# A change to a kernel

A Trainium2 kernel in raw Bass. Each change is traced through the code before it is run; then its result is given, and at the end why.

## The inputs

From the reference program:

~~~python
D_MODEL = 1024
BATCH = 1
SEQ = 512
DEPTH = 2
DEC_BATCH = 8
DEC_SEQ = 8
PAST_LEN = 1024
PAGE_SIZE = 128
N_A = DEPTH // 2
N_B = DEPTH - N_A
DN_HEADS = 6
DN_DK = 128
DN_DV = 128
DN_CONV = 4
DN_CHUNK = 64
DN_QKV = DN_HEADS * (2 * DN_DK + DN_DV)
DN_WIDTH = DN_HEADS * DN_DV
SB_HEADS = 12
SB_DH = 64
SB_WIDTH = SB_HEADS * SB_DH
SB_BIAS_INIT = -9.0
Q_BLOCK = 128
N_MEM = 256
MEM_HEADS = 4
MEM_DH = 64
MEM_WIDTH = MEM_HEADS * MEM_DH
D_FF = 2816
FFN_CONV = 3
EPS = 1e-6
A_DN_COLS = DN_QKV + DN_WIDTH + 2 * DN_HEADS
A_IN_COLS = A_DN_COLS + MEM_WIDTH
A_MIX = DN_WIDTH + MEM_WIDTH
B_IN_COLS = SB_WIDTH + MEM_WIDTH
B_MIX = SB_WIDTH + MEM_WIDTH
kernel_name = "yoco_deltanet_stickbreaking_decoder_step"
~~~

The reference program's inputs, by name, type and shape:

~~~text
x_prompt: float32 [1, 512, 1024]
x_sample: float32 [8, 8, 1024]
mem_prompt: float32 [1, 256, 1024]
cache_k: float32 [80, 128, 12, 64]
cache_v: float32 [80, 128, 12, 64]
page_table: int32 [8, 8]
cache_mem_k: float32 [2, 8, 256, 4, 64]
cache_mem_v: float32 [2, 8, 256, 4, 64]
state_dn: float32 [1, 8, 6, 128, 128]
state_dn_conv: float32 [1, 8, 3, 2304]
state_ffn_conv: float32 [2, 8, 2, 5632]
norm_mix_pre: float32 [2, 1024]
norm_mix_post: float32 [2, 1024]
norm_ffn_pre: float32 [2, 1024]
norm_ffn_post: float32 [2, 1024]
w_in_a: float32 [1, 1024, 3340]
w_out_a: float32 [1, 1024, 1024]
dn_conv_w: float32 [1, 4, 2304]
dn_a_log: float32 [1, 6]
dn_dt_bias: float32 [1, 6]
dn_o_gain: float32 [1, 128]
kv_norm: float32 [1024]
w_kv: float32 [1024, 1536]
w_in_b: float32 [1, 1024, 1024]
w_out_b: float32 [1, 1024, 1024]
sb_bias: float32 [1, 12]
mem_norm: float32 [2, 1024]
w_mem_kv: float32 [2, 1024, 512]
ffn_w_up: float32 [2, 1024, 5632]
ffn_conv_w: float32 [2, 3, 5632]
ffn_conv_b: float32 [2, 5632]
ffn_w_down: float32 [2, 2816, 1024]
~~~

## The kernel

This version passes the check below. Parts that the changes do not touch are left out, as marked.

~~~python
from contextlib import ExitStack
import numpy as np
import concourse.bass as bass
from concourse import mybir
from concourse.alu_op_type import AluOpType as ALU
ACT = mybir.ActivationFunctionType
F32 = mybir.dt.float32
F32R = mybir.dt.float32r
I32 = mybir.dt.int32
AX_X = mybir.AxisListType.X
P = 128
D_MODEL = 1024
KD = D_MODEL // P
SEQ = 512
DEC_B, DEC_T = 8, 8
NS = DEC_B * DEC_T
NT = SEQ + NS
# ... lines 18 to 20 left out
DN_TAPS, FF_TAPS = 4, 3
# ... lines 22 to 26 left out
PAGES = 8
NC = PAGES + 1
QC = 2 * DEC_T
ZW = PAGES * P + NS
# ... lines 31 to 42 left out
class Steps:
    def __init__(self, sem, names):
        self.sem, self.names, self.n, self.next = sem, names, len(names), 0
    def mark(self, name):
        assert self.names[self.next % self.n] == name, (name, self.names[self.next % self.n])
        self.next += 1
        return 1
    def at(self, name, turn=0):
        return (turn + 1) * self.n + self.names.index(name) + 1
    def skip(self, eng, turn, *names):
        for name in names:
            self.mark(name)
        before = self.at(names[0], turn) - 1
        if before:
            eng.wait_ge(self.sem, before)
        eng.sem_inc(self.sem, len(names))
SETS = 6
# ... lines 60 to 62 left out
def constants():
# ... lines 64 to 71 left out
    row, col = np.arange(P)[:, None, None], np.arange(NS)[None, None, :]
    batch = np.array([[2 * block_of(k, r // 32)[0] + r % 32 // 16 for k in range(SETS)] for r in range(P)])[:, :, None]
# ... lines 74 to 80 left out
UNITS = dict(UNIT_PLAN)
# ... lines 82 to 101 left out
def build(nc, d):
    with ExitStack() as ctx:
# ... lines 104 to 107 left out
        PB = ctx.enter_context(nc.psum_tensor("PB", [P, 8, 512], F32))
        hT = sb("hT", P, KD, NT)
        at = nc.sbuf_base
# ... lines 111 to 140 left out
        pages = sb("pages", 1, DEC_B * PAGES, dt=I32)
        ones, ident = common[:, 0:P], common[:, P:2 * P]
# ... lines 143 to 146 left out
        strict8 = pconst[:, P + SEQ:P + SEQ + SETS * NS]
        pick = pconst[:, P + SEQ + SETS * NS:P + SEQ + SETS * NS + 2 * SB_H].rearrange("p (k h) -> p k h", k=2)
        CSB = P + SEQ + SETS * NS + 2 * SB_H
# ... lines 150 to 242 left out
        mask4 = small[0:NS, 44:48]
        vmask = [a[0:NS, :, :].rearrange("p h n -> p (h n)")[:, 0:512].rearrange("p (b n) -> p b n", b=4)
# ... lines 245 to 248 left out
        def bank(b, rows=P, T=P):
            return PB[0:rows, b, 0:3 * P].rearrange("p (h n) -> p h n", h=3)[:, :, 0:T]
        def steps(prefix, table):
            return {e: Steps(sem(f"{prefix}_{e}"), names.split()) for e, names in table.items()}
        def dn_table(n, sample):
# ... lines 254 to 263 left out
            if sample:
                pe += "sv0 sv1 nt0 nt1 o0 o1 sa0 sb0 sa1 sb1 os0 os1 "
                pe += " ".join(f"sa{h} sb{h}" for h in range(2, DN_H))
            else:
                pe += "vn0 vn1 o0 o1 s0 s1 os0 os1"
# ... lines 269 to 287 left out
            return dict(pe=pe, act=act, dve=dve, pool=pool)
        dn_p = steps("dn", dn_table(LEVELS, False))
        dn_s = steps("dns", dn_table(LEVELS_S, True))
# ... lines 291 to 314 left out
        def act_rstd(act, dst, b, lo, n):
            return nc.scalar.activation(dst[:, lo:lo + n], PB[:, 4 + b, 0:n], ACT.Ln, bias=epsc, scale=1.0 / D_MODEL)
# ... lines 317 to 341 left out
        def act_mem_value(act, dst, bank_):
            for t in range(2):
                last = nc.scalar.activation(dst(t), PB[:, bank_, t * P:(t + 1) * P], ACT.Copy, scale=rcm[:, t:t + 1])
# ... lines 345 to 369 left out
        def act_scaled(act, name, k, m, dst, part=None):
            g = GAINS.index(name)
            for b in range(2) if part is None else (part,):
                last = nc.scalar.activation(dst[:, k, PART[b]], PB[:, 2 * b + m, 0:HALF], ACT.Copy, scale=gains[:, g, k:k + 1])
# ... lines 374 to 407 left out
        def act_x_of(act, name, c):
            _, h, _ = PLACE[name]
            nc.scalar.activation(h[:, c, :], hT[:, c, :], ACT.Copy,
# ... lines 411 to 425 left out
        def act_pre(act, name, after, b, c):
# ... lines 427 to 430 left out
            nc.scalar.activation(h[:, c, PART[b]], hT[:, c, PART[b]], ACT.Copy,
# ... lines 432 to 504 left out
        def act_hi(act, name, i, k, first=0):
# ... lines 506 to 509 left out
            nc.scalar.activation(wparts[:, 0, k, :], ring[:, k, :], ACT.Copy).then_inc(hi_ready, 1)
# ... lines 511 to 520 left out
        def act_xhi(act, name, ready, chunks=None):
            x, h, _ = PLACE[name]
            for c in chunks or range(dict(XSPLIT)[name]):
                ready(c)
                nc.scalar.activation(h[:, hi_at(name, c), :], x[:, c, :], ACT.Copy).then_inc(xhi, 1)
        def hi_at(name, c):
            return hi_row[c] if name.startswith("down") else c
        def x_lo(eng, ops, name, chunks=None):
            x, h, lo = PLACE[name]
            for c in chunks or range(dict(XSPLIT)[name]):
# ... lines 531 to 623 left out
        def pe_split(pe, name, pairs=None, end=None, between=None):
# ... lines 625 to 631 left out
            def turn_v(i, k, first=False):
# ... lines 633 to 635 left out
                for t in range(NCH + 1):
                    m = P if t < NCH else NS
                    last = nc.tensor.transpose(PB[0:m, 6 + t // NCH, t % NCH * P:(t % NCH + 1) * P],
                                               vstage[k][:, t * P:t * P + m], ident)
# ... lines 640 to 727 left out
        def act_conv(act):
            cb, u0, wts = conv_base["in_a"], UNIT0["in_a"], dnw
            with act.Fori(0, QKV // 2) as i:
                for k in range(2):
# ... lines 732 to 736 left out
                    nc.scalar.activation(acc[:, k, 0:SEQ], rawp[:, k, 0:SEQ], ACT.Copy, scale=w)
                    nc.scalar.activation(acc[:, k, SEQ:NT].rearrange("p (b t) -> p b t", b=DEC_B), raws[:, k, :, 0:DEC_T],
                                         ACT.Copy, scale=w).then_inc(tapped, 1)
# ... lines 740 to 747 left out
        def act_ffn(act, layer, ahead):
            name = f"up{layer}"
            u0, cb, wts = UNIT0[name], conv_base[name], ffw[:, layer, :, :]
            def turn(i):
                for k in range(2):
# ... lines 753 to 757 left out
                    nc.scalar.activation(acc[:, k, 0:SEQ], rawp[:, k, 0:SEQ], ACT.Copy, scale=w)
                    nc.scalar.activation(acc[:, k, SEQ:NT].rearrange("p (b t) -> p b t", b=DEC_B), raws[:, k, :, 0:DEC_T],
                                         ACT.Copy, scale=w).then_inc(tapped, 1)
                act.wait_ge(conv_done, 2 * i + (cb + 3))
                nc.scalar.activation(gate, acc[:, 0, :], ACT.Gelu_apprx_tanh,
                                     bias=scalar_of(wts, 2 * i, FF_TAPS)).then_inc(gated, 2)
# ... lines 764 to 855 left out
        TILES = [(P, 0, NCH), (NS, NCH, NCH + 1)]
        baP = PB[:, 6, 0:(NCH + 1) * 2 * DN_H].rearrange("p (t x) -> p t x", x=2 * DN_H)
        rcP = [PB[:, 7, t * P:(t + 1) * P] for t in range(NCH)] + [PB[:, 6, P:2 * P]]
        row_factor = [PB[:, 7, 0:NCH * P:P], PB[0:NS, 6, P:P + 1]]
# ... lines 860 to 868 left out
        def pe_turn_tokens(pe):
            pe.wait_ge(ba_out, 1)
            for t in range(NCH + 1):
                m = min(P, NT - t * P)
                nc.tensor.transpose(baP[0:m, t, :], ba_rows[:, t * P:t * P + m], ident[0:2 * DN_H, 0:2 * DN_H])
                last = nc.tensor.transpose(rcP[t][0:m, :], rstd_in[:, t * P:t * P + m], ident)
# ... lines 875 to 889 left out
        def act_tokens(act):
# ... lines 891 to 899 left out
            for m, a, b in TILES:
                last = nc.scalar.activation(tX[0:m, a:b, :], tX[0:m, a:b, :], ACT.Ln, bias=onec[0:m, :])
# ... lines 902 to 973 left out
        def dn_pe(pe, s, c, before, levels, T, sample):
# ... lines 975 to 1007 left out
            def kt(g):
                wait("act", f"eg{g}")
                for h in range(3):
                    last = nc.tensor.transpose(bank(6 + g, T, P)[:, h, :], kn[:, 3 * g + h, 0:T], ident)
                last.then_inc(S_, mark(f"kt{g}"))
            def vt(g):
                wait("pool", "vst")
                wait("dve", f"lb{g}")
                for h in range(3):
                    last = nc.tensor.transpose(bank(4 + g, T, P)[:, h, :], vst[:, 3 * g + h, 0:T], ident)
                last.then_inc(S_, mark(f"vt{g}"))
            def t0(g):
                wait("dve", f"tt0{g}")
                for h in range(3):
                    last = nc.tensor.transpose(bank(2 * g, T, T)[:, h, :], TT[0:T, 3 * g + h, 0:T], ident[0:T, 0:T])
                last.then_inc(S_, mark(f"t0{g}"))
            for step, g in ((kk, 0), (kq, 0), (kk, 1), (kt, 0), (kt, 1), (kq, 1), (vt, 0), (t0, 0), (vt, 1), (t0, 1)):
                step(g)
            for l in range(1, levels):
                if l > 1:
                    wait("pool", f"bt{l}")
                for g in G:
                    if l == 1:
                        wait("pool", f"bt1_{g}")
                        wait("act", f"t0{g}")
# ... lines 1033 to 1103 left out
            for g in G:
                wait("act", f"nt{g}")
                pe.wait_ge(mem_out, NCH + 4 + g)
                for h in range(3):
                    last = nc.tensor.transpose(bank(2 + g, T, P)[:, h, :], Tm[:, 3 * g + h, T:], ident)
                last.then_inc(S_, mark(f"nt{g}"))
            for g in G:
                wait("act", f"vn{g}")
                nc.tensor.matmul(bank(4 + g, P, T), ident, heads(Tm, g, P, T), start=True, stop=False)
# ... lines 1113 to 1129 left out
        def dn_act(act, s, c, before, levels, T, sample, cols):
# ... lines 1131 to 1140 left out
            for g in G:
                f = factors[:, :, 3 * g:3 * g + 3, 0:T]
                wait("pe", f"ss{g}")
                nc.scalar.activation(f, PB[:, 2 * g:2 * g + 2, 0:3 * P].rearrange("p a (h n) -> p a h n", h=3)[:, :, :, 0:T], ACT.Ln,
                                     bias=epsc).then_inc(S_, mark(f"l{g}"))
# ... lines 1146 to 1152 left out
            for g in G:
                wait("pe", f"t0{g}")
                nc.scalar.activation(heads(Tm, g, T, T), bank(2 * g, T, T), ACT.Copy).then_inc(S_, mark(f"t0{g}"))
            for l in range(1, levels):
                for g in G:
                    wait("pe", f"m{l}_{g}")
                    nc.scalar.activation(heads(M1, g, T, T), bank(g, T, T), ACT.Copy).then_inc(S_, mark(f"m{l}_{g}"))
            if not sample:
                for g in G:
                    wait("pe", f"wt{g}")
                    nc.scalar.activation(heads(WTn, g, P, T), bank(g, P, T), ACT.Copy, scale=-1.0).then_inc(S_, mark(f"wt{g}"))
                for g in G:
                    wait("pe", f"vn{g}")
                    nc.scalar.activation(heads(vnew, g, T, P), bank(2 + g, T, P), ACT.Copy).then_inc(S_, mark(f"vn{g}"))
            else:
                for g in G:
                    wait("pe", f"wt{g}")
                    nc.scalar.activation(qdec[:, 3 * g:3 * g + 3, T:], bank(g, P, T), ACT.Copy,
                                         scale=-1.0).then_inc(S_, mark(f"wt{g}"))
                for g in G:
                    wait("pe", f"sv{g}")
                    nc.scalar.activation(heads(Tm, g), bank(4 + g), ACT.Copy).then_inc(S_, mark(f"nt{g}"))
# ... lines 1175 to 1177 left out
                for g in G:
                    wait("pe", f"nt{g}")
                    nc.scalar.activation(heads(vnew, g, T, P), bank(2 + g, T, P), ACT.Copy).then_inc(S_, mark(f"vn{g}"))
# ... lines 1181 to 1183 left out
            for g in G:
                wait("pe", f"os{g}")
                nc.scalar.activation(heads(ro, g, P, T), bank(2 + g if sample else g, P, T), ACT.Ln, bias=epsc,
# ... lines 1187 to 1190 left out
        def dn_dve(dve, s, c, before, levels, T, sample, cols, out):
# ... lines 1192 to 1215 left out
            def tt0(g):
                wait("pool", f"bt0_{g}")
                nc.vector.tensor_tensor(heads(TT, g, T, T), ident[0:T, 0:T].unsqueeze(1).to_broadcast([T, 3, T]),
# ... lines 1219 to 1222 left out
            def at(g):
                wait("pe", f"kq{g}")
                nc.vector.tensor_tensor(heads(gamT, g, T, T), bank(2 * g + 1, T, T), heads(gamT, g, T, T), ALU.mult).then_inc(S_, mark(f"at{g}"))
# ... lines 1226 to 1289 left out
        def dn_pool(pool, s, c, before, levels, T, sample, vcols):
# ... lines 1291 to 1304 left out
            a, b = six(ident[0:T, 0:T], 0)
# ... lines 1306 to 1339 left out
        def dn_run(eng, e, fn, extra, after=lambda i, value: None):
# ... lines 1341 to 1347 left out
            fn(eng, dn_s, NCH, (dn_p, NCH - 1), LEVELS_S, NS, True, *extra(NCH))
# ... lines 1349 to 1374 left out
        def pe_mem(pe, layer):
# ... lines 1376 to 1395 left out
            def turn(t):
# ... lines 1397 to 1399 left out
                for x in range(8 if t < NCH else 4):
                    last = nc.tensor.transpose(PB[:, 4 + x // 4, (x % 4) * P:(x % 4 + 1) * P],
                                               prob[t % 2][:, x // 2, (x % 2) * P:(x % 2 + 1) * P], ident)
# ... lines 1403 to 1415 left out
            def sample_mixed():
# ... lines 1417 to 1426 left out
                for x in range(4):
                    last = nc.tensor.transpose(PB[:, 6, x * P:(x + 1) * P], prob[0][:, 2 + x // 2, x % 2 * P:(x % 2 + 1) * P],
                                               ident)
# ... lines 1430 to 1447 left out
        def act_mem(act, layer):
            def exped(t):
                act.wait_ge(m_maxed, nth(layer, t))
                if t >= 2:
                    act.wait_ge(m_turned, nth(layer, t - 2))
                for h in range(4 if t < NCH else 2):
                    src = (PB[:, 2 * (t % 2) + h // 2, (h % 2) * N_MEM:(h % 2 + 1) * N_MEM] if t < NCH
                           else PB[:, h, 0:N_MEM])
                    last = nc.scalar.activation(prob[t % 2][:, h, :], src, ACT.Exp, bias=vmax[t % 2][:, h:h + 1],
                                                accum_out=vsum[t % 2][:, h:h + 1])
                last.then_inc(m_exped, 1)
            def copied(t):
                act.wait_ge(m_turned, nth(layer, t))
                if t >= 2:
                    act.wait_ge(m_mixed, nth(layer, t - 2))
                if t < NCH:
                    nc.scalar.activation(probT[t % 2][:, :, :], PB[:, 4:6, :].rearrange("p a (x t) -> p (a x) t", t=P),
                                         ACT.Copy).then_inc(m_copied, 1)
                else:
                    nc.scalar.activation(probT[0][:, 0:4, :], PB[:, 4, :].rearrange("p (x t) -> p x t", x=4),
                                         ACT.Copy).then_inc(m_copied, 1)
            def put(t):
                act.wait_ge(m_mixed, nth(layer, t))
                nc.scalar.activation(mixT[:, 6:8, t * P:(t + 1) * P],
                                     PB[:, 6 + t % 2, 0:2 * P].rearrange("p (f t) -> p f t", f=2), ACT.Copy).then_inc(m_out, 1)
            exped(0)
            exped(1)
            for t in range(NCH):
                copied(t)
                if t:
                    put(t - 1)
                if t + 2 <= NCH:
                    exped(t + 2)
            copied(NCH)
            put(NCH - 1)
            act.wait_ge(m_mixed, nth(layer, NCH))
            nc.scalar.activation(prob[0][:, 2:4, :], PB[:, 2:4, 0:N_MEM], ACT.Copy).then_inc(m_moved, 1)
            act.wait_ge(m_back, layer + 1)
            for e in range(2):
                for f in range(MEMC):
                    h = 2 * f + e
                    src = PB[64 * e:64 * e + 64, 6, :].rearrange("p (g f b x) -> p g f b x", g=2, f=MEMC, b=4)
                    last = nc.scalar.activation(
                        mixT[64 * e:64 * e + 64, 6 + f, SEQ:NT].rearrange("p (g b t) -> p g b t", g=2, b=4),
                        src[:, :, f, :, 8 * h:8 * h + 8], ACT.Copy)
            last.then_inc(m_out, 1)
        def dve_mem(dve, layer):
            def maxed(t):
                dve.wait_ge(m_scored, nth(layer, t))
                if t >= 2:
                    dve.wait_ge(m_exped, nth(layer, t - 2))
                if t < NCH:
                    nc.vector.tensor_reduce(vmax[t % 2], PB[:, 2 * (t % 2):2 * (t % 2) + 2, :].rearrange("p a (e m) -> p (a e) m", e=2),
                                            AX_X, ALU.max, negate=True).then_inc(m_maxed, 1)
                else:
                    nc.vector.tensor_reduce(vmax[0][:, 0:2], PB[:, 0:2, 0:N_MEM], AX_X, ALU.max, negate=True).then_inc(m_maxed, 1)
            def scaled(t):
                n = 4 if t < NCH else 2
                dve.wait_ge(m_exped, nth(layer, t))
                nc.vector.reciprocal(vrec[t % 2][:, 0:n], vsum[t % 2][:, 0:n]).then_inc(dv.sem, dv.inc())
                dve.wait_ge(dv.sem, dv.value)
                nc.vector.tensor_tensor(prob[t % 2][:, 0:n, :], prob[t % 2][:, 0:n, :],
                                        vrec[t % 2][:, 0:n].unsqueeze(2).to_broadcast([P, n, N_MEM]),
                                        ALU.mult).then_inc(m_scaled, 1)
            maxed(0)
            maxed(1)
            for t in range(NCH + 1):
                scaled(t)
                if t + 2 <= NCH:
                    maxed(t + 2)
        def pool_mem(pool, layer):
            if layer:
                for e in range(2):
                    nc.gpsimd.tensor_copy(qblk[64 * e:64 * e + 64, :, :, 8 * e:8 * e + 8],
                                          mixT[64 * e:64 * e + 64, 0:SBC, SEQ:NT].rearrange("p c (b t) -> p c b t", b=DEC_B))
            for h in range(4):
                e = h % 2
                last = nc.gpsimd.tensor_copy(qmblk[64 * e:64 * e + 64, h // 2, :, 8 * h:8 * h + 8],
                                             mq[64 * e:64 * e + 64, h // 2, SEQ:NT].rearrange("p (b t) -> p b t", b=DEC_B))
            last.then_inc(m_asked, 1)
            pool.wait_ge(m_asked, layer + 1)
# ... lines 1529 to 1535 stand in the diff
        sP = [stats[:, 0:1280], stats[:, 1280:2560]]
        col_in_bank = [0, 0, 0, 384]
        GROUPS = [(0,), (1, 3), (2,)]
        FILLS = [f"c{e}{i}" for e in range(2) for i in range(3)] + [f"z{i}" for i in range(6)] + ["v"]
        PAST = PAGES * P
        zS, sS = membuf[:, 0:ZW], membuf[:, ZW:2 * ZW]
        wT = membuf[:, 2 * ZW:2 * ZW + NC * P].rearrange("p (c r) -> p c r", c=NC)
        oS = membuf[:, 3328:3328 + 2 * P]
        qz = big[:, 12288:12288 + DEC_B * SBC * 32].rearrange("p (b f x) -> p b f x", b=DEC_B, f=SBC)
        SLOTS, GRAN = 6, 2048
        page_in = [[sem(f"{q}page_in{i}") for i in range(SLOTS)] for q in ("sp_", "pool_")]
        page_used = sem("page_used")
        q_ready, bias_ready = sem("q_ready"), sem("bias_ready")
        grans = [("k", 0, x % 2, x // 2) for x in range(4)]
        for k in range(SETS):
            if k + 1 < SETS:
                grans += [("k", k + 1, x % 2, x // 2) for x in range(4)]
            grans += [("v", k, x // 2, x % 2) for x in range(4)]
        gran_no = {g: n for n, g in enumerate(grans)}
        gran_pages = [8 if g[1] % 3 == 1 else 4 for g in grans]
        def narrow(n):
            return int(grans[n][1] % 3 == 1)
        def slot(n):
            return big[:, n % SLOTS * GRAN:(n % SLOTS + 1) * GRAN]
        def landed(n):
            return 16 * sum(gran_pages[m] for m in range(n % SLOTS, n + 1, SLOTS) if narrow(m) == narrow(n))
        def gran_cols(n, g):
            k = grans[n][1]
            if k % 3 == 1:
                return slot(n).rearrange("p (r c n) -> p r c n", r=2, c=4)[:, g // 2, :, g % 2 * P:(g % 2 + 1) * P]
            return slot(n).rearrange("p (c n) -> p c n", c=4)[:, :, g * P:(g + 1) * P]
        def fill_no(p, name):
            at = FILLS.index(name)
            if p == PAIRS - 1 and name == "v":
                at -= 6
            return 6 + 13 * p + at if p >= 0 else at - 6
        def filling(n):
            if n < 6:
                return -1, FILLS[6 + n]
            p, at = divmod(n - 6, 13)
            return p, "v" if p == PAIRS - 1 and at == 6 else FILLS[at]
        def bank_of(p, name):
            return fill_no(p, name) % 4
        def wait_bank(pe, p, name):
            n = fill_no(p, name) - 4
            if n < 0:
                return
            q, was = filling(n)
            if was == "v":
                pe.wait_ge(hd["act"].sem, hd["act"].at("o", q))
            else:
                pe.wait_ge(hd["dve"].sem, hd["dve"].at(was.replace("c", "d").replace("z", "e"), q))
        def region(bank_, j):
            return PB[:, bank_, col_in_bank[j]:col_in_bank[j] + SEQ - j * P]
        def zreg(a, j):
            return a[:, zoff[j]:zoff[j] + SEQ - j * P]
        def zbuf(p, e):
            return zP[2 * (p % 2) + e]
        halves_of = [slice(0, 64), slice(64, 128)]
        def pe_pair_z(pe, p):
            s = hd["pe"]
            for i, js in enumerate(GROUPS):
                for e in range(2):
                    wait_bank(pe, p - 1, f"z{2 * i + e}")
                for x, j in enumerate(js):
                    for e, half in enumerate(halves_of):
                        last = nc.tensor.matmul(region(bank_of(p - 1, f"z{2 * i + e}"), j), kvT[half, p, j * P:(j + 1) * P],
                                                mixT[half, p, j * P:SEQ], start=True, stop=True)
                        if x == len(js) - 1:
                            last.then_inc(s.sem, s.mark(f"z{2 * i + e}"))
        def pe_head_c(pe, p, e):
            s = hd["pe"]
            pe.wait_ge(hd["dve"].sem, hd["dve"].at(f"x{e}", p - 1))
            for i, js in enumerate(GROUPS):
                wait_bank(pe, p, f"c{e}{i}")
                for j in js:
                    r, behind = region(bank_of(p, f"c{e}{i}"), j), range(j + 1, NCH)
                    last = nc.tensor.matmul(r, suffix, zreg(sP[e], j), start=True, stop=not behind)
                    for jj in behind:
                        last = nc.tensor.matmul(r[:, (jj - j) * P:], ones, zreg(sP[e], jj), start=False, stop=jj == NCH - 1)
                last.then_inc(s.sem, s.mark(f"c{e}{i}"))
        def pe_pair_v(pe, p):
            s = hd["pe"]
            pe.wait_ge(hd["act"].sem, hd["act"].at("w1", p))
            wait_bank(pe, p, "v")
            for j in range(NCH):
                for e, half in enumerate(halves_of):
                    last = nc.tensor.matmul(PB[half, bank_of(p, "v"), j * P:SEQ], vtok[:, j, p * P + half.start:p * P + half.stop],
                                            zreg(zbuf(p, e), j), start=j == 0, stop=j == NCH - 1)
            last.then_inc(s.sem, s.mark("v"))
        def pe_set_z(pe, k):
            S = st["pe"]
            if k == 0:
                pe.wait_ge(q_ready, 1)
            for span in range(2):
                if k and span == 0:
                    pe.wait_ge(st["act"].sem, st["act"].at("t0", k - 1))
                if k and span == 1:
                    pe.wait_ge(st["dve"].sem, st["dve"].at("t1", k - 1))
                for bb in range(2):
                    n = gran_no["k", k, bb, span]
                    pe.wait_ge(page_in[narrow(n)][n % SLOTS], landed(n))
                    for g in range(4):
                        pair, f = block_of(k, g)
                        last = nc.tensor.matmul(PB[32 * g:32 * g + 32, 4 + span, :].rearrange("p (c n) -> p c n", c=4),
                                                qz[:, 2 * pair + bb, f, :], gran_cols(n, g), start=bb == 0, stop=bb == 1)
                    last.then_inc(page_used, 1)
            if k:
# ... lines 1644 to 1656 stand in the diff
        def pe_set_t(pe, k):
            S = st["pe"]
            pe.wait_ge(st["act"].sem, st["act"].at("xw", k))
            for u in range(2):
                for c in range(4):
# ... lines 1662 to 1668 stand in the diff
                pe.wait_ge(st["dve"].sem, st["dve"].at("t1", k))
                pe.wait_ge(st["act"].sem, st["act"].at("m", k))
            else:
                pe.wait_ge(st["act"].sem, st["act"].at("yn", k))
            for span in range(2):
                n = gran_no["v", k, bb, span]
                pe.wait_ge(page_in[narrow(n)][n % SLOTS], landed(n))
                for c in range(4):
                    for g in range(4):
                        last = nc.tensor.matmul(PB[32 * g:32 * g + 32, 6 + bb, 0:P], wT[:, 4 * span + c, 32 * g:32 * g + 32],
                                                gran_cols(n, g)[:, c, :], start=span == 0 and c == 0, stop=False)
                last.then_inc(page_used, 1)
            for g in range(4):
                f = block_of(k, g)[1]
                last = nc.tensor.matmul(PB[32 * g:32 * g + 32, 6 + bb, 0:P], wT[0:NS, PAGES, 32 * g:32 * g + 32],
                                        vnew64[0:NS, f * P:(f + 1) * P], start=False, stop=True)
# ... lines 1685 to 1691 stand in the diff
            st["pe"].skip(pe, -1, "a0", "a1")
# ... lines 1693 to 1714 stand in the diff
            act.wait_ge(hd["dve"].sem, hd["dve"].at(f"d{e}2", p))
            nc.scalar.activation(zbuf(p, e), zbuf(p, e), ACT.Exp).then_inc(s.sem, s.mark(f"w{e}"))
        def act_head_s(act, p, e):
            s = hd["act"]
            act.wait_ge(hd["dve"].sem, hd["dve"].at(f"m{e}", p - 1))
            nc.scalar.activation(sP[e], sP[e], ACT.Exp).then_inc(s.sem, s.mark(f"a{e}"))
            act.wait_ge(s.sem, s.at(f"a{e}", p - 1))
            nc.scalar.activation(sP[e], sP[e], ACT.Ln, bias=onec).then_inc(s.sem, s.mark(f"l{e}"))
        def act_pair_o(act, p):
            s = hd["act"]
            act.wait_ge(hd["pe"].sem, hd["pe"].at("v", p))
            nc.scalar.activation(mixT[:, p, 0:SEQ], PB[:, bank_of(p, "v"), :], ACT.Copy).then_inc(s.sem, s.mark("o"))
        def act_set_t(act, k):
            S = st["act"]
            act.wait_ge(st["pe"].sem, st["pe"].at("t0", k))
# ... lines 1730 to 1736 stand in the diff
            pair, f0 = block_of(k, 0)
            for e in range(2):
                half = slice(64 * e, 64 * e + 64)
                for bb in range(2):
                    x = 16 * bb + 8 * e
                    src = PB[half, 6, (2 + bb) * P:(3 + bb) * P]
                    if k % 3 == 1:
                        dst = mixT[half, f0:f0 + 2, SEQ:NT].rearrange("p f (r b t) -> p r b f t", b=2, t=DEC_T)[
                            :, pair:pair + 2, bb, :, :]
                        src = src.rearrange("p (r f x) -> p r f x", r=2, x=32)[:, :, :, x:x + DEC_T]
                    else:
                        dst = mixT[half, 0:4, SEQ + (2 * pair + bb) * DEC_T:SEQ + (2 * pair + bb + 1) * DEC_T]
                        src = src.rearrange("p (f x) -> p f x", x=32)[:, :, x:x + DEC_T]
                    last = nc.scalar.activation(dst, src, ACT.Copy)
            last.then_inc(S.sem, S.mark("m"))
        def act_set_y(act, k):
            S = st["act"]
            bias = sbias[:, k % 3 % 2:k % 3 % 2 + 1]
            for span in range(2):
                act.wait_ge(page_used, gran_no["k", k, 1, span] + 1)
# ... lines 1757 to 1763 stand in the diff
            nc.scalar.activation(sS, sS, ACT.Exp).then_inc(S.sem, S.mark("xe"))
            act.wait_ge(S.sem, S.at("xe", k - 1))
            nc.scalar.activation(sS, sS, ACT.Ln, bias=onec).then_inc(S.sem, S.mark("xl"))
        def act_set_w(act, k):
            S = st["act"]
            act.wait_ge(st["dve"].sem, st["dve"].at("d", k))
            nc.scalar.activation(zS, zS, ACT.Exp).then_inc(S.sem, S.mark("xw"))
        def act_set_o(act, k, bb):
            S = st["act"]
            act.wait_ge(st["pe"].sem, st["pe"].at(f"a{bb}", k))
# ... lines 1774 to 1813 stand in the diff
            for i, js in enumerate(GROUPS):
                dve.wait_ge(hd["pe"].sem, hd["pe"].at(f"c{e}{i}", p))
                for j in js:
                    z = zreg(zbuf(p, e), j)
                    last = nc.vector.tensor_tensor(z, z, region(bank_of(p, f"c{e}{i}"), j), ALU.subtract)
                last.then_inc(s.sem, s.mark(f"d{e}{i}"))
        def dve_pair_z(dve, p):
            s = hd["dve"]
            if p >= 2:
                dve.wait_ge(hd["pe"].sem, hd["pe"].at("v", p - 2))
            if p == 1:
                dve.wait_ge(stored, 2 * 16)
            for i, js in enumerate(GROUPS):
                for e in range(2):
                    dve.wait_ge(hd["pe"].sem, hd["pe"].at(f"z{2 * i + e}", p - 1))
                    h = 2 * p + e
                    for j in js:
                        last = nc.vector.scalar_tensor_tensor(out=zreg(zbuf(p, e), j), in0=region(bank_of(p - 1, f"z{2 * i + e}"), j),
                                                              scalar=biash[:, h:h + 1], in1=strict[:, 0:SEQ - j * P],
                                                              op0=ALU.add, op1=ALU.add)
                    last.then_inc(s.sem, s.mark(f"e{2 * i + e}"))
        def dve_head_m(dve, p, e):
            s = hd["dve"]
            dve.wait_ge(s.sem, s.at(f"e{4 + e}", p - 1))
            nc.vector.tensor_scalar(sP[e], zbuf(p, e), 40.0, None, ALU.min).then_inc(s.sem, s.mark(f"m{e}"))
        def dve_head_s(dve, p, e):
            s = hd["dve"]
            dve.wait_ge(hd["act"].sem, hd["act"].at(f"l{e}", p - 1))
            nc.vector.tensor_tensor(sP[e], sP[e], zbuf(p, e), ALU.max).then_inc(s.sem, s.mark(f"x{e}"))
        def dve_set_t(dve, k):
            S = st["dve"]
            dve.wait_ge(st["pe"].sem, st["pe"].at("t1", k))
            nc.vector.tensor_copy(wT[:, 4:8, :], PB[:, 5, :].rearrange("p (c r) -> p c r", c=4)).then_inc(S.sem, S.mark("t1"))
        def dve_set_k(dve, k):
            S = st["dve"]
            dve.wait_ge(st["act"].sem, st["act"].at("yn", k - 1))
            nc.vector.tensor_tensor(zS[:, PAST:ZW], zS[:, PAST:ZW], strict8[:, k * NS:(k + 1) * NS],
                                    ALU.add).then_inc(S.sem, S.mark("k"))
            dve.wait_ge(S.sem, S.at("k", k - 1))
            nc.vector.tensor_scalar(sS, zS, 40.0, None, ALU.min).then_inc(S.sem, S.mark("n"))
        def dve_set_s(dve, k):
            S = st["dve"]
            dve.wait_ge(st["act"].sem, st["act"].at("xl", k - 1))
            nc.vector.tensor_tensor(sS, sS, zS, ALU.max).then_inc(S.sem, S.mark("s"))
        def dve_set_c(dve, k):
            S = st["dve"]
            dve.wait_ge(S.sem, S.at("s", k - 1))
            back = sS[:, ::-1]
            nc.vector.tensor_tensor_scan(back, back, back, 0.0, ALU.add, ALU.max).then_inc(S.sem, S.mark("c"))
        def dve_set_d(dve, k):
            S = st["dve"]
            dve.wait_ge(S.sem, S.at("c", k - 1))
            nc.vector.tensor_tensor(zS, zS, sS, ALU.subtract).then_inc(S.sem, S.mark("d"))
        def dve_sb(dve):
            nc.vector.tensor_tensor(pick, pick, biash[:, :].unsqueeze(1).to_broadcast([P, 2, SB_H]),
                                    ALU.mult).then_inc(dv.sem, dv.inc())
            dve.wait_ge(dv.sem, dv.value)
            nc.vector.tensor_reduce(sbias[:, :], pick, AX_X, ALU.add).then_inc(bias_ready, 1)
            hd["dve"].skip(dve, -1, "d00", "d01", "d02", "d10", "d11", "d12")
            st["dve"].skip(dve, -1, "d", "t1")
            dve_set_k(dve, 0)
            dve_pair_z(dve, 0)
            dve_head_m(dve, 0, 0)
            dve_head_m(dve, 0, 1)
            dve_set_s(dve, 0)
            dve_head_s(dve, 0, 0)
            dve_set_c(dve, 0)
            dve_head_s(dve, 0, 1)
            dve_set_d(dve, 0)
            for p in range(PAIRS):
                dve_head_d(dve, p, 0)
                if p:
                    dve_set_d(dve, p)
                dve_head_d(dve, p, 1)
                dve_set_t(dve, p)
                if p + 1 < PAIRS:
                    dve_pair_z(dve, p + 1)
                    dve_head_m(dve, p + 1, 0)
                    dve_head_m(dve, p + 1, 1)
                    dve_head_s(dve, p + 1, 0)
# ... lines 1894 to 1897 left out
        def page_loader(eng):
# ... lines 1899 to 1901 left out
            def keep_pages(*pairs):
                for at in [a for a in page_at if a // (2 * PAGES) not in pairs]:
                    del page_at[at]
                for pair in pairs:
                    for at in range(2 * pair * PAGES, 2 * (pair + 1) * PAGES):
                        if at not in page_at:
                            page_at[at] = page_number(at)
            def page_loads(n):
# ... lines 1910 to 1916 left out
                for x in range(gran_pages[n]):
                    at = (2 * (pair + x // 4) + bb) * PAGES + 4 * span + x % 4
# ... lines 1919 to 1944 left out
        def dve_v(dve, u):
# ... lines 1946 to 1948 left out
            nc.vector.tensor_copy(vnew64[0:NS, col], PB[0:NS, 7, 0:P]).then_inc(v_read, 1)
# ... lines 1950 to 1981 left out
        def _(pe):
# ... lines 1983 to 1988 left out
            for t in range(2):
                last = nc.tensor.transpose(PB[:, 6, t * P:(t + 1) * P], rstd[:, t * P:(t + 1) * P], ident)
# ... lines 1991 to 2012 left out
        def _(act):
# ... lines 2014 to 2036 left out
            for layer in range(2):
                if layer:
# ... lines 2039 to 2042 left out
                    act.wait_ge(hd["act"].sem, hd["act"].at("o", PAIRS - 1))
                    act.wait_ge(st["act"].sem, st["act"].at("m", SETS))
# ... lines 2045 to 2050 left out
                def gated_chunk(c):
                    y0 = 1 + conv_base[f"up{layer}"] // 2
                    act.wait_ge(y_ready, y0 + (c + 1 if c < 18 else FF))
# ... lines 2054 to 2161 left out
        def _(sp):
# ... lines 2163 to 2250 left out
            sp.dma_start(d["o_vs"], vnew64[0:NS, :]).then_inc(kv_stored, 16)
# ... lines 2252 to 2277 left out
def kernel(**inputs):
# ... lines 2279 to 2309 left out
    arrays = {
        "xT": A(np.concatenate([x["x_prompt"].reshape(SEQ, -1), x["x_sample"].reshape(NS, -1)]).T.reshape(nu, P, NT)),
# ... lines 2312 to 2331 left out
    outs = {"o_y": (nu, P, NT), "o_dns_p": (P, DN_H, P), "o_dns_s": (DN_H, P, DEC_B, P),
            "o_dnconv": (P, QKV * (DEC_B + 1) * (DN_TAPS - 1)), "o_ffconv": (2, P, 2 * FF * (DEC_B + 1) * (FF_TAPS - 1)),
            "o_k": (P, SBC, NT), "o_v": (P, NCH, SBC * P), "o_vs": (NS, SBC * P), "o_mkv": (P, 2 * 2 * 2 * N_MEM)}
# ... lines 2335 to 2357 left out
~~~

## The check

Each version is built for the chip and then run in the instruction-level simulator with its race detector on. The run must end, and the outputs must be finite and agree with the reference within bounds. A version can fail by a data race, a semaphore race, a deadlock, NaN or inf, wrong values, a read of memory that it has not written, or a refusal by the build. The simulator fills memory that was never written with NaN and refuses most reads of bytes that still belong to an earlier tile. The race detector takes semaphore waits and drains, with what follows from them, as order. Queue order serves between TensorE's matmuls and transposes, except in the row-tile case below; on another engine it does not order a compute instruction's write after an earlier compute instruction's read, whatever the distance. It also counts as data races, when nothing orders them, two engines on one PSUM bank and 32-partition quadrant, reads included; two matmuls from different row tiles of one tiling mode into one bank and quadrant; and two Pool instructions in which different Q7 cores both read or both write the same 16 partitions, the cores being counted from each operand's start partition. A wait on an engine's compute instruction covers its earlier compute instructions. Most reads of SBUF or PSUM bytes last written under another tensor's name are refused, padding included.

## Change 1, to the kernel above

~~~diff
--- before.py
+++ after.py
@@ -1529,7 +1529,7 @@
         PAIRS = SB_H // 2
         hd = steps("hd", dict(pe="c00 c01 c02 c10 c11 c12 z0 z1 z2 z3 z4 z5 v", act="w0 w1 a0 l0 a1 l1 o",
                               dve="d00 d01 d02 d10 d11 d12 e0 e1 e2 e3 e4 e5 m0 m1 x0 x1"))
-        st = steps("st", dict(pe="r t0 t1 t2 zn a0 a1", act="xw t0 t2 m y0 y1 yn xe xl o0 o1", dve="d t1 k n s c"))
+        st = steps("st", dict(pe="t0 t1 t2 r zn a0 a1", act="xw o0 o1 t0 t2 m y0 y1 yn xe xl", dve="d t1 k n s c"))
         zoff = [0, 512, 896, 1152]
         zP = [xs_[:, 0:1280], xs_[:, 1280:2560], xs_[:, 2560:3840],
               mkv[:, :, :, :, :].rearrange("p l w c n -> p (l w c n)")[:, 0:1280]]
@@ -1644,13 +1644,13 @@
                 pe.wait_ge(st["act"].sem, st["act"].at("t2", k - 1))
             for g in range(4):
                 pair, f = block_of(k, g)
-                last = nc.tensor.matmul(PB[32 * g:32 * g + 32, 7, 0:NS],
+                last = nc.tensor.matmul(PB[32 * g:32 * g + 32, 7, 2 * P:2 * P + NS],
                                         qblk[:, f, 2 * pair:2 * pair + 2, :].rearrange("p b x -> p (b x)"),
                                         kvT[:, f, SEQ:NT], start=True, stop=True)
             last.then_inc(S.sem, S.mark("zn"))
         def pe_set_r(pe, k):
             S = st["pe"]
-            pe.wait_ge(st["act"].sem, st["act"].at("o1", k))
+            pe.wait_ge(st["act"].sem, st["act"].at("o1", k + 1))
             for bb in range(2):
                 last = nc.tensor.transpose(PB[:, 6, (2 + bb) * P:(3 + bb) * P], oS[:, bb * P:(bb + 1) * P], ident)
             last.then_inc(S.sem, S.mark("r"))
@@ -1662,7 +1662,7 @@
                     last = nc.tensor.transpose(PB[:, 4 + u, c * P:(c + 1) * P], zS[:, (4 * u + c) * P:(4 * u + c + 1) * P],
                                                ident)
                 last.then_inc(S.sem, S.mark(f"t{u}"))
-            nc.tensor.transpose(PB[0:NS, 7, 0:P], zS[:, PAST:ZW], ident).then_inc(S.sem, S.mark("t2"))
+            nc.tensor.transpose(PB[0:NS, 7, P:2 * P], zS[:, PAST:ZW], ident).then_inc(S.sem, S.mark("t2"))
         def pe_set_a(pe, k, bb):
             S = st["pe"]
             if bb == 0:
@@ -1685,7 +1685,7 @@
             last.then_inc(S.sem, S.mark(f"a{bb}"))
         def pe_sb(pe):
             hd["pe"].skip(pe, -1, "c00", "c01", "c02", "c10", "c11", "c12")
-            st["pe"].skip(pe, -1, "r", "t0", "t1", "t2")
+            st["pe"].skip(pe, -1, "t0", "t1", "t2", "r")
             pe_set_z(pe, 0)
             pe_pair_z(pe, 0)
             hd["pe"].skip(pe, -1, "v")
@@ -1693,22 +1693,27 @@
             for p in range(PAIRS):
                 pe_head_c(pe, p, 0)
                 if p:
+                    pe_set_a(pe, p - 1, 0)
+                pe_head_c(pe, p, 1)
+                if p:
                     pe_set_a(pe, p - 1, 1)
-                pe_head_c(pe, p, 1)
+                pe_set_t(pe, p)
+                if p + 1 < PAIRS:
+                    pe_pair_z(pe, p + 1)
+                else:
+                    hd["pe"].skip(pe, p, "z0", "z1", "z2", "z3", "z4", "z5")
                 if p:
                     pe_set_r(pe, p - 1)
                 else:
                     st["pe"].skip(pe, 0, "r")
-                pe_set_t(pe, p)
+                pe_pair_v(pe, p)
                 if p + 1 < PAIRS:
-                    pe_pair_z(pe, p + 1)
                     pe_set_z(pe, p + 1)
                 else:
-                    hd["pe"].skip(pe, p, "z0", "z1", "z2", "z3", "z4", "z5")
                     st["pe"].skip(pe, p, "zn")
-                pe_pair_v(pe, p)
-                pe_set_a(pe, p, 0)
+            pe_set_a(pe, SETS - 1, 0)
             pe_set_a(pe, SETS - 1, 1)
+            st["pe"].skip(pe, SETS, "t0", "t1", "t2")
             pe_set_r(pe, SETS - 1)
         def act_head_w(act, p, e):
             s = hd["act"]
@@ -1730,7 +1735,7 @@
             nc.scalar.activation(wT[:, 0:4, :], PB[:, 4, :].rearrange("p (c r) -> p c r", c=4),
                                  ACT.Copy).then_inc(S.sem, S.mark("t0"))
             act.wait_ge(st["pe"].sem, st["pe"].at("t2", k))
-            nc.scalar.activation(wT[0:NS, PAGES, :], PB[0:NS, 7, 0:P], ACT.Copy).then_inc(S.sem, S.mark("t2"))
+            nc.scalar.activation(wT[0:NS, PAGES, :], PB[0:NS, 7, P:2 * P], ACT.Copy).then_inc(S.sem, S.mark("t2"))
         def act_set_m(act, k):
             S = st["act"]
             act.wait_ge(st["pe"].sem, st["pe"].at("r", k + 1))
@@ -1757,7 +1762,7 @@
                 nc.scalar.activation(zS[:, 512 * span:512 * span + 512], PB[:, 4 + span, :], ACT.Identity,
                                      bias=bias).then_inc(S.sem, S.mark(f"y{span}"))
             act.wait_ge(st["pe"].sem, st["pe"].at("zn", k - 1))
-            nc.scalar.activation(zS[:, PAST:ZW], PB[:, 7, 0:NS], ACT.Identity, bias=bias).then_inc(S.sem, S.mark("yn"))
+            nc.scalar.activation(zS[:, PAST:ZW], PB[:, 7, 2 * P:2 * P + NS], ACT.Identity, bias=bias).then_inc(S.sem, S.mark("yn"))
         def act_set_s(act, k):
             S = st["act"]
             act.wait_ge(st["dve"].sem, st["dve"].at("n", k - 1))
@@ -1774,40 +1779,44 @@
             nc.scalar.activation(oS[:, bb * P:(bb + 1) * P], PB[:, 6 + bb, 0:P], ACT.Copy).then_inc(S.sem, S.mark(f"o{bb}"))
         def act_sb(act):
             hd["act"].skip(act, -1, "w0", "w1")
-            st["act"].skip(act, -1, "xw", "t0", "t2", "m")
+            st["act"].skip(act, -1, "xw", "o0", "o1", "t0", "t2", "m")
             act.wait_ge(bias_ready, 1)
             act_set_y(act, 0)
             act_set_s(act, 0)
             act_head_s(act, 0, 0)
             act_head_s(act, 0, 1)
             hd["act"].skip(act, -1, "o")
-            st["act"].skip(act, -1, "o0", "o1")
             for p in range(PAIRS):
                 more = p + 1 < PAIRS
                 if p == 0:
                     act_set_w(act, 0)
+                    st["act"].skip(act, 0, "o0", "o1")
                 act_head_w(act, p, 0)
                 if p:
+                    act_set_w(act, p)
+                    act_set_o(act, p - 1, 0)
                     act_set_o(act, p - 1, 1)
-                    act_set_w(act, p)
                 act_head_w(act, p, 1)
                 act_set_t(act, p)
+                if more:
+                    act_head_s(act, p + 1, 0)
                 if p:
                     act_set_m(act, p - 1)
                 else:
                     st["act"].skip(act, 0, "m")
                 if more:
-                    act_head_s(act, p + 1, 0)
+                    act_head_s(act, p + 1, 1)
+                    act_pair_o(act, p)
                     act_set_y(act, p + 1)
-                    act_head_s(act, p + 1, 1)
                     act_set_s(act, p + 1)
                 else:
                     hd["act"].skip(act, p, "a0", "l0", "a1", "l1")
                     st["act"].skip(act, p, "y0", "y1", "yn", "xe", "xl")
-                act_pair_o(act, p)
-                act_set_o(act, p, 0)
+                    act_pair_o(act, p)
+            st["act"].skip(act, SETS, "xw")
+            act_set_o(act, SETS - 1, 0)
             act_set_o(act, SETS - 1, 1)
-            st["act"].skip(act, SETS, "xw", "t0", "t2")
+            st["act"].skip(act, SETS, "t0", "t2")
             act_set_m(act, SETS - 1)
         def dve_head_d(dve, p, e):
             s = hd["dve"]
~~~

### Trace

1. The hunks, in order.
- `st` tables: pe becomes "t0 t1 t2 r zn a0 a1" (n=7), act becomes "xw o0 o1 t0 t2 m y0 y1 yn xe xl" (n=11). dve stays at n=6.
- `pe_set_z`: the zn output moves to bank 7, columns 256:320.
- `pe_set_r`: waits on act `o1` at turn k+1.
- `pe_set_t`: the t2 output moves to bank 7, columns 128:256.
- `pe_sb`: skips are reordered; a0 of set p-1 moves into trip p; r follows `pe_pair_z`; `pe_pair_v` precedes `pe_set_z`.
- `act_set_t`, `act_set_y`: reads follow the moved bank 7 columns.
- `act_sb`: skips and calls are reordered.

2. Do the builder asserts in `mark` hold? PE st: skip t0 t1 t2 r, zn, then line 1692 (untouched, above the hunk) skips a0 a1. Trip 0: t0 t1 t2, skip r, zn. Trip p≥1: a0 a1 close the previous turn, then t0 t1 t2 r zn. Tail: a0 a1, skip t0 t1 t2, r. ACT st: skip of six, y0 y1 yn xe xl; trip 0: xw, skip o0 o1, t0 t2, skip m, y0..xl; trip p: xw o0 o1 t0 t2 m y0..xl; tail: skip xw, o0 o1, skip t0 t2, m. The hd orders c, z, v and w0 w1 a0 l0 a1 l1 o are kept. SETS=6, PAIRS=12//2=6. Every sequence matches its table.

3. Turn numbers. `at(name, turn) = (turn+1)*n + index + 1`. PE trip p marks a0, a1 in turn p-1 for set p-1: `act_set_o(k)` waits `at("a{bb}", k)`, correct. r(p-1) is marked in turn p: `act_set_m(k)` waits `at("r", k+1)`, correct. o0, o1 of set p-1 are marked in ACT turn p, so `at("o1", k + 1)` is right: for k=0 it is 22+3=25, and the ACT count is 11 (prologue), 22 (trip 0), xw 23, o0 24, o1 25. `act_set_y(k)` marks yn in turn k-1. Skips: `skip(act, 0, "o0", "o1")` waits 12 and xw(0) gives 12; `skip(pe, SETS, "t0", ...)` waits 49 = a1 of turn 5 (42+7); `skip(act, SETS, "xw")` waits 77 after seven full turns; `skip(act, SETS, "t0", "t2")` waits 80 = o1; `skip(pe, p, "zn")` at p=5 waits 46 = r of turn 5. The values agree.

4. Is there a cycle? Trip p, middle. PE: c0(p), a0(p-1), c1(p), a1(p-1), t(p), z(p+1), r(p-1), v(p), set_z(p+1).
- a0(p-1) waits dve t1(p-1) and act `m` turn p-1, both issued in trip p-1. a1(p-1) waits act `yn` turn p-1, from `act_set_y(p)` at the end of ACT trip p-1, which needs PE set_z(p), issued at the end of PE trip p-1.
- t(p) waits xw(p); ACT issues it after w0(p), needing dve d02(p) and `d`(p). `dve_set_d(p)` needs c, s, and xl of turn p-1, from ACT trip p-1.
- DVE at the end of trip p: `dve_head_s(p+1, 0)` waits l0, which ACT issues after t(p), needing m0(p+1), needing PE z(p+1), issued before r(p-1). Then ACT m(p-1) needs r(p-1), needing o1, earlier on ACT.
- Lines 1894 to 1897 (rest of the DVE trip) are left out. They must hold `dve_head_s(p+1,1)` (mark x1) and k n s c in table order. l1 comes on ACT before `act_pair_o` and `act_set_y`, and depends only on m1, so x1 before k is met. x1 after k: k needs yn, needing set_z(p+1), needing v(p), act t0, t2, dve t1 of turn p; none needs x1. c0(p+1) needs x0 and `wait_bank`, which wait on dve d/e marks or act `o`(p), issued before set_y. No cycle either way.
- Pages: use order is K0, K1 (trip 0), V0 (trip 1), K2, V1, and so on, which equals `grans` (k0, k1, v0, k2, v1). For K the order in `pe_set_z` is span outer, bb inner, matching `(x % 2, x // 2)`; V is bb outer, matching. `page_used ≥ gran_no+1` counts in order: K1 is n=4..7, with span 0 ending at n=5, value 6.

5. Bank 7 holds a1 (0:128), t2 (128:256), zn (256:320). The Trainium skill, "PSUM — Partial Sum Buffer", states that two engines on one bank and quadrant collide even at disjoint columns, so each pair is tested.
- zn(p+1) write against ACT read t2(p): `pe.wait_ge(... at("t2", k - 1))`. This also covers o1(p-1), earlier on ACT than t2(p).
- a1(p-1) write against ACT read yn of set p: `at("yn", k)` with k=p-1, closed.
- ACT read o1(p-1) waits a1. Next PE write to bank 7 is t2(p) in `pe_set_t(p)`, whose only printed wait is `at("xw", k)`.
- In the old order, `act_set_o(act, p - 1, 1)` came before `act_set_w(act, p)`, so the wait on xw(p) covered o1(p-1). In the new order `act_set_w(act, p)` comes first, then o0 and o1. For p=1: PE waits act ≥ 23 (22+1), while o1 is 25.
- Does another wait of PE before t2(p) cover 25? PE waits in trip p before t: dve x0, x1, `wait_bank` (dve d/e, act hd `o` of an earlier pair, issued in an earlier ACT trip), dve t1(p-1), act m and yn of turn p-1. All come before o1 on ACT; the DVE marks depend on ACT l0, l1, yn, xl of earlier trips. The body of `pe_set_t` is printed whole: wait xw, loops over u and c, the transpose, marks, then the t2 transpose. No further wait appears.
- ACT's side: `act_set_o(p-1, 1)` waits only a1 and reads `PB[:, 7, 0:P]`, all four quadrants. It does not wait on t2; that wait arrives later in `act_set_t`. The transpose writes `PB[0:NS, 7, P:2 * P]`, partitions 0 to 63, quadrants 0 and 1. Nothing orders the TensorE write with the ScalarE read of bank 7, quadrants 0 and 1. Both follow a1(p-1) and xw(p) directly. The columns are disjoint, so data survive in the simulator, but the check counts the pair as a race. First occurrence is p=1.

6. Bank 6: a0(p-1) writes 0:128 after `m` of turn p-1, which covers reading r(p-2) and o0(p-2). r(p-1) waits o1, covering o0. m waits r. Closed by those three waits and the wait of `act_set_o` on `a0`.

7. Banks 4, 5: set_z(p+1) waits act t0 and dve t1; t(p) waits xw(p), which covers y0, y1 of set p. Ordered.

8. SBUF. `wT` written by act t0(p), t2(p): they wait PE t0(p), t2(p), issued after a1(p-1), whose reads are thereby covered; dve t1 likewise. `zS` rewritten by `act_set_y(p+1)` after `page_used` from later PE matmuls than t(p). `oS` rewritten by o0(p-1) after a0(p-1), later on PE than r(p-2). `mixT` columns SEQ:NT written by m are disjoint from the 0:SEQ reads of `pe_pair_z`.

9. Written-bits: a1's group opens with `start=True` and completes before t2 in queue order, and zn is a single start-stop matmul per quadrant; values hold.

10. Weighing. The build asserts pass, semaphore values agree and no cycle appears. The one fault is in step 5: swapping xw ahead of o1 removes the order between ScalarE's read of bank 7 and the t2 transpose. It is unordered on every schedule from trip 1, so the race detector should report a PSUM bank conflict.

Verdict before the run: it fails with a data race (chance of passing: 7 in 100).

### Result

The version failed with a data race.

~~~text
PsumBankConflict: PSUM bank conflict (core 0): Activation READ(PB) and the earlier PE WRITE(PB) both use PSUM bank 7, partitions 0-31, and nothing orders them: the earlier instruction is PE instruction #7284 and engine Activation is only synchronized with PE instructions through #7275.
Prior Instruction I-4190 :  PE Matmult out=[dt.float32@PB_set+3712:[[4096, 64], [1, 128]]] in=[dt.float32@common_set+128:[[256, 128], [1, 128]], dt.float32@membuf_set+1024:[[4096, 128], [1, 64]]] start_tensor_calc=True stop_tensor_calc=True is_transpose=True tile_size=(128, 64) tile_position=(0, 0)  update:S[st_pe]++1
Current Instruction I-7469 : ACT Activation wait:S[st_pe]>=14 out=[dt.float32@membuf_set+3456:[[4096, 128], [1, 128]]] in=[dt.float32@PB_set+3584:[[4096, 128], [1, 128]], 0, 1, 0] func=ActivationFunctionType.Copy  update:S[st_act]++1
~~~

## Trying a fix

Step 5 found this fault. I-4190 is the `t2` transpose (PB+3712 is bank 7, column 128); I-7469 is `act_set_o(act, 0, 1)`, waiting st_pe>=14, `a1` of set 0. For p=1, PE must await st_act 25, not 23; before `t0`, that also orders ACT's later `t0` increment.

~~~diff
--- before.py
+++ after.py
@@ -1657,5 +1657,5 @@
         def pe_set_t(pe, k):
             S = st["pe"]
-            pe.wait_ge(st["act"].sem, st["act"].at("xw", k))
+            pe.wait_ge(st["act"].sem, st["act"].at("o1", k))
             for u in range(2):
                 for c in range(4):
~~~

The wait at `o1` of turn k covers `xw` of that turn and both copies of set k-1, so `t2` follows the bank 7 read. For k=0 the skip supplies 14 after `xw` at 12. No cycle arises: `o0` and `o1` need only `a0` and `a1`, earlier on PE, and precede `w1` on ACT. The main risk is another conflict hidden by this first report, perhaps with left-out DVE lines. Chance of passing: 87 in 100.

The patched version passed the check.

The run confirms that the wait on `o1` removes the conflict and that no second fault shows; the patched version was not run on a chip. The patch cures the fault but orders more than needed: the `t0` and `t1` transposes write banks 4 and 5 and now also wait for both copies. It gives up that overlap; `xw` stays ahead on ACT. A second wait, on `o1` just before the `t2` transpose, with the wait on `xw` kept before `t0`, looks sufficient by the code, untested.

## Why change 1 failed

Before the change, `act_set_o(act, p - 1, 1)` preceded `act_set_w(act, p)`, so the wait on `xw` also covered the read of bank 7. The rule comes from the check and the Trainium skill page "PSUM — Partial Sum Buffer": two engines on one bank and quadrant need an order, disjoint columns included. That page reports `PSUM_COLLISION`, status 1004 and wrong reads when such accesses overlap in time, so a chip would be exposed (not run).

The trace in hindsight. Step 5 decided it: it compared the value that `pe_set_t` waits for with the value that o1 gives, and named the pair and its first trip. Step 4 inferred the content of the left-out end of the DVE trip; the patched version, which leaves that call order alone, ran to its end without a deadlock. Step 5's "data survive in the simulator" was not tested. Its list of PE's waits before `t` omits those on `page_in` in `pe_set_a`, and most of the loader behind them is left out; the message says that nothing orders the pair.

To carry over. When the steps counted on one engine's semaphore are reordered, list for each wait on that semaphore the earlier reads and writes it used to cover, and recompute whether its value still reaches them or another wait orders them. Moving PSUM outputs to other columns of the same bank and quadrant does not separate two engines.
